# A change to a kernel

A Trainium2 kernel in raw Bass. Each change is traced through the code before it is run; then its result is given, and at the end why.

## The inputs

From the reference program:

~~~python
D_MODEL = 1024
BATCH = 1
SEQ = 512
DEPTH = 2
GRID_W = 64
CTX_LEN = 256
HG_HEADS = 4
HG_DK = 128
HG_DV = 128
HG_WIDTH = HG_HEADS * HG_DK
HG_VWIDTH = HG_HEADS * HG_DV
F_MIN = 1e-30
RET_HEADS = 4
RET_DK = 128
RET_DV = 256
RET_QK = RET_HEADS * RET_DK
RET_V = RET_HEADS * RET_DV
ROPE_BASE = 10000.0
CHUNK = 64
N_GROUPS = 4
EXPERTS_PER_GROUP = 8
N_EXPERTS = N_GROUPS * EXPERTS_PER_GROUP
TOP_K = 2
D_EXPERT = 256
MOE_BLOCK = 128
N_MOD = 6
EPS = 1e-6
IN_SIZES = (HG_WIDTH, HG_WIDTH, HG_WIDTH, HG_VWIDTH, HG_VWIDTH, RET_QK, RET_QK, RET_V, RET_V, D_MODEL, D_MODEL)
D_IN = sum(IN_SIZES)
IN_SPLITS = tuple(int(s) for s in np.cumsum(IN_SIZES)[:-1])
kernel_name = 'hybrid_hgrn2_retention_hmoe_block'
_drawn_inputs = setup_inputs
def setup_inputs(seed: int = 0) -> dict:
    key = jax.random.key(seed)
    ks = jax.random.split(key, 26)
    f32 = jnp.float32
    d = D_MODEL
    def nrm(k, shape, scale):
        return jax.random.normal(k, shape, f32) * scale
    base_decay_logit = jnp.asarray(np.log(2.0 ** (5 + np.arange(RET_HEADS)) - 1.0), f32)
    return {
        'x': nrm(ks[0], (BATCH, SEQ, d), 1.0),
        'c': nrm(ks[1], (BATCH, d), 1.0),
        'ctx': nrm(ks[2], (BATCH, CTX_LEN, d), 1.0),
        'c_ctx': nrm(ks[3], (d,), 1.0),
        'w_mod': nrm(ks[4], (DEPTH, d, N_MOD * d), 0.5 * d ** -0.5),
        'b_mod': nrm(ks[5], (DEPTH, N_MOD * d), 0.02),
        'norm_mix_w': 1.0 + nrm(ks[6], (DEPTH, d), 0.05),
        'norm_ffn_w': 1.0 + nrm(ks[7], (DEPTH, d), 0.05),
        'w_in': nrm(ks[8], (DEPTH, d, D_IN), d ** -0.5),
        'hgrn_lb_logits': nrm(ks[9], (2, DEPTH, HG_WIDTH), 1.0),
        'hgrn_norm_w': 1.0 + nrm(ks[10], (DEPTH, HG_VWIDTH), 0.05),
        'ret_decay_logit': base_decay_logit + nrm(ks[11], (DEPTH, 2, RET_HEADS), 0.1),
        'ret_gn_w': 1.0 + nrm(ks[12], (DEPTH, RET_V), 0.05),
        'w_o_hgrn': nrm(ks[13], (DEPTH, HG_VWIDTH, d), HG_VWIDTH ** -0.5),
        'w_o_ret': nrm(ks[14], (DEPTH, RET_V, d), RET_V ** -0.5),
        'w_out': nrm(ks[15], (DEPTH, d, d), d ** -0.5),
        'router_group_w': nrm(ks[16], (DEPTH, d, N_GROUPS), d ** -0.5),
        'router_group_b': nrm(ks[17], (DEPTH, N_GROUPS), 0.01),
        'router_expert_w': nrm(ks[18], (DEPTH, d, N_EXPERTS), d ** -0.5),
        'router_expert_b': nrm(ks[19], (DEPTH, N_EXPERTS), 0.01),
        'expert_w_gate': nrm(ks[20], (DEPTH, N_EXPERTS, d, D_EXPERT), d ** -0.5),
        'expert_w_up': nrm(ks[21], (DEPTH, N_EXPERTS, d, D_EXPERT), d ** -0.5),
        'expert_w_down': nrm(ks[22], (DEPTH, N_EXPERTS, D_EXPERT, d), D_EXPERT ** -0.5),
        'final_norm_w': 1.0 + nrm(ks[23], (d,), 0.05),
    }
def setup_inputs(seed=0):
    import zlib
    import numpy as np
    out = dict(_drawn_inputs(seed))
    spreads = {}
    factors = {'hgrn_lb_logits': 6.256,
     'hgrn_norm_w': 4.887,
     'ret_gn_w': 4.771,
     'router_group_b': 45.223,
     'router_expert_b': 22.775,
     'norm_ffn_w': 2.721}
    for name, (base, spread) in spreads.items():
        noise = np.random.default_rng([zlib.crc32(name.encode()), seed]).standard_normal(out[name].shape)
        drawn = base * np.exp(spread * noise) if base else spread * noise
        out[name] = jnp.asarray(drawn.astype(out[name].dtype))
    for name, factor in factors.items():
        out[name] = (out[name] * factor).astype(out[name].dtype)
    return out
~~~

## The kernel

This version passes the check below. Parts that the changes do not touch are left out, as marked.

~~~python
from contextlib import ExitStack
import concourse.bass as bass
from concourse import mybir
F32 = mybir.dt.float32
F32R = mybir.dt.float32r
BF16 = mybir.dt.bfloat16
I32 = mybir.dt.int32
U32 = mybir.dt.uint32
ALU = mybir.AluOpType
ACT = mybir.ActivationFunctionType
AX = mybir.AxisListType
P = 128
D = 1024
KD = D // P
LAT, CTX = 512, 256
TOK = CTX + LAT
TT = TOK // P
DEPTH = 2
SEG = ((0, CTX, 1), (CTX, TOK, 0))
HEADS = 4
# ... lines 21 to 26 stand in the diff
EPS = 1e-6
F_MIN = 1e-30
QSCALE = float(P) ** -0.5
NG, NPG = 4, 8
NE = NG * NPG
DE = 256
BLK = 128
TOPK = 2
NBMAX = NE + TOPK * TOK // BLK
NBMAX += NBMAX % 2
CAP = NBMAX * BLK
MC = P + NBMAX * NE + NE + NBMAX + P + TT + 1
XW = TOK + P
GROUPS = [("ff", 512, 0), ("fb", 1024, 0), ("q", 0, 0), ("v", 1536, 1), ("g", 2048, 0),
          ("rq", 2560, 0), ("rk", 3072, 0), ("rv0", 3584, 1), ("rv1", 4096, 1), ("rg0", 4608, 0), ("rg1", 5120, 0),
          ("ga0", 5632, 0), ("ga1", 6144, 0), ("gb0", 6656, 0), ("gb1", 7168, 0)]
NHG = 5
TILES = [(g, m) for g, (_, _, tm) in enumerate(GROUPS) for m in range(4)]
# ... lines 45 to 53 left out
NMOD = 6 * D // 512
USES = NMOD + len(GROUPS) + 4
V_BMOD, V_MIX, V_FFN, V_HGN, V_GN, V_FIN, V_RB, V_LB, V_N = 0, 48, 56, 64, 68, 76, 84, 85, 101
PER_LAYER = {}
for _n, _names in (
        (NMOD, "mod_mm mod_ev"), (len(TILES), "proj_mm proj_ev"), (len(TILES) + 16, "whi wlo"), (HEADS * TT, "rghi rglo"), (KD, "mhi mlo"), (KD, "y_mm y_ev out_mm sq_mix sq_ffn"),
        (16 * 12, "vec_ld"), (1, "final_vec idx0 plan slots vec_mm modT_mm ms_mix ms_ffn rstd_mix rstd_ffn lg_mm lgT Lg_mm rank_mm amod"),
        (16 * STEPS // 2, "spill0 spill1"), (16, "rot_ld x_spill x_back wohg mc_ld idx_clr idxs"), (HEADS, "hgate oT_mm hr"), (16, "rg_ld dist_ld"),
# ... lines 62 to 65 left out
        (2 * HEADS, "rot_mm rot"), (2, "Mb gd"), (3, "gx"), (1, "onehot idx_mm idxs"), (TT, "yc yp"), (3, "pre pre_a"), (4 * HEADS, "dt"), (4 * TT, "m8"),
# ... lines 67 to 73 left out
def ntile(L):
    return len(tiles(L))
def segs(L):
    return SEG if L < DEPTH - 1 else SEG[1:]
def silent(L, u):
    return L == DEPTH - 1 and u % NPART == 0
def spoken(L, u):
    return sum(not silent(L, v) for v in range(u))
# ... lines 82 to 86 left out
def build(nc, a):
    with ExitStack() as ctx:
# ... lines 89 to 91 left out
        def sem(name):
            if name not in sems:
                sems[name] = ctx.enter_context(nc.semaphore(name))
            return sems[name]
        def after(name, L, n):
            return sem(name), L * PER_LAYER.get(name, 0) + n
# ... lines 98 to 118 left out
        arena = sb("arena", [P, AR])
# ... lines 120 to 137 left out
        E = ar(15360, 8 * PART, a=8)
        QL = ar(17408, 7 * PART, a=7)
        KL = ar(19200, 7 * PART, a=7)
        Pc = ar(20992, 4 * (C + 1), a=4)
        ff = ar(21252, PART)
        kk = sb("kk", [P, 2, PART])
# ... lines 144 to 149 left out
        S = ar(22924, 3 * P, a=3)
# ... lines 151 to 182 left out
        tri, jm = mc[:, 0:P], mc[:, P:P + NBMAX * NE].rearrange("p (j e) -> p j e", e=NE)
        io = mc[:, P + NBMAX * NE:P + NBMAX * NE + NE]
        jrow = mc[:, P + NBMAX * NE + NE:MC - P - TT - 1]
# ... lines 186 to 196 left out
        OB = ar(15104, 3 * TOPK * TT * NBMAX // 2).bitcast(BF16).rearrange("p (c a b) -> p c a b", c=3, a=TOPK * TT)
        idxs = sb("idxs", [P, NBMAX], I32)
        idxc = sb("idxc", [P, 2], I32)
        ebi = sb("ebi", [1, NBMAX + 2], I32)
        ps = ctx.enter_context(nc.psum_tensor("ps", [P, 8, 512], F32))
# ... lines 202 to 212 left out
        def uses(L):
            out = [a["w_mod"][L][:, g * 512:(g + 1) * 512] for g in range(NMOD)]
# ... lines 215 to 217 left out
        def used(L, n):
            if n < NMOD:
                return after("mod_mm", L, n + 1)
            n -= NMOD
# ... lines 222 to 245 left out
        def ret_gate(dve, L, i):
            h, t = divmod(i, ntile(L))
# ... lines 248 to 256 left out
        def split_weights(L, q):
            return (L * USES + NMOD + len(GROUPS) + q // 4) % 2, slice((q % 4) * P, (q % 4 + 1) * P)
        block = ctx.enter_context(nc.Block())
        @block.sync
        def _(sp):
# ... lines 262 to 273 left out
            def weights(L, i, b, which, e=None):
                if e is None:
                    e = sp.value_load(ebi[0:1, bass.ds(2 * i + b, 1)], min_val=0, max_val=NE - 1)
# ... lines 277 to 285 left out
                        dst = w[:, 0:4096].rearrange("p (k n) -> p k n", k=8)[:, :, o:o + 256]
                        src = a[n][L].rearrange("e (p k) n -> e p k n", k=8)[sel].rearrange("e p k n -> (e p) k n")
                        sp.dma_start(dst, src).then_inc(sem(f"wgu{b}_{L}"), 16)
                else:
                    src = a["expert_w_down"][L].rearrange("e (p k) n -> e p (k n)", k=2)[sel].rearrange("e p n -> (e p) n")
                    sp.dma_start(w[:, 4096:6144], src).then_inc(sem(f"wd{b}_{L}"), 16)
            def vectors(L):
                vl = sem("vec_ld")
                for r, x in ((V_BMOD, a["b_mod"][L]), (V_MIX, a["norm_mix_w"][L]), (V_FFN, a["norm_ffn_w"][L]),
                             (V_HGN, a["hgrn_norm_w"][L]), (V_GN, a["ret_gn_w"][L]), (V_FIN, a["final_norm_w"])):
                    x = x.rearrange("(k p) -> k p", p=P)
                    sp.dma_start(vrow[r:r + x.shape[0], :], x).then_inc(vl, 16)
                sp.dma_start(vrow[V_LB:V_LB + 16, :], a["hgrn_lb_logits"].rearrange("d l (h p) -> (d l h) p", p=P)).then_inc(vl, 16)
                sp.dma_start(vrow[V_RB:V_RB + 1, 0:NG], a["router_group_b"][L:L + 1, :]).then_inc(vl, 16)
                sp.dma_start(vrow[V_RB:V_RB + 1, NG:NG + NE], a["router_expert_b"][L:L + 1, :]).then_inc(vl, 16)
                sp.dma_start(dec[:, 0, :], a["ret_decay_logit"][L].rearrange("d h -> (d h)").partition_broadcast(P)).then_inc(vl, 16)
                sp.dma_start(wrt[:, :, 0:NG], a["router_group_w"][L].rearrange("(k p) n -> p k n", p=P)).then_inc(vl, 16)
# ... lines 303 to 309 stand in the diff
                            sp.wait_ge(sem("x_cp"), KD)
                        sp.dma_start(xsp, xT[:]).then_inc(sem("x_spill"), 16)
                    fill(L * USES + n + 2)
            sp.dma_start(cst[:], a["cst"]).then_inc(sem("cst_ld"), 16)
            sp.dma_start(ccrow[0:8, :], a["c"].rearrange("a (k p) -> (a k) p", p=P)).then_inc(sem("cst_ld"), 16)
            sp.dma_start(ccrow[8:16, :], a["c_ctx"].rearrange("(k p) -> k p", p=P)).then_inc(sem("cst_ld"), 16)
            fill(0)
            sp.dma_start(xrow[:, 0:2, :], a["ctx"][0].rearrange("(t p) d -> p t d", p=P)).then_inc(sem("x_ld"), 16)
            sp.dma_start(xrow[:, 2:6, :], a["x"][0].rearrange("(t p) d -> p t d", p=P)).then_inc(sem("x_ld"), 16)
            fill(1)
            sp.wait_ge(sem("init"), 1)
            vectors(0)
            for L in range(DEPTH):
                base = L * USES
                if L == 0:
                    modulation_weights(0)
                for k, (g, m) in enumerate(TILES):
# ... lines 327 to 339 left out
                    if k + 1 == len(TILES) or TILES[k + 1][0] != g:
                        fill(base + NMOD + g + 2)
# ... lines 342 to 357 left out
                for h in range(2, HEADS):
                    sp.wait_ge(*after("pv_mm", L, ntile(L) * (h - 1)))
                    head_load(L, h)
                sp.wait_ge(*after("rg_done", L, HEADS * ntile(L)))
                for m in range(KD):
# ... lines 363 to 366 left out
                    if m in (3, 7):
                        fill(base + NMOD + len(GROUPS) + (0 if m == 3 else 1) + 2)
                sp.wait_ge(*after("y_mm", L, KD))
                sp.dma_start(xT[:], xsp).then_inc(sem("x_back"), 16)
                fill(base + NMOD + len(GROUPS) + 2 + 2)
                fill(base + NMOD + len(GROUPS) + 3 + 2)
# ... lines 373 to 379 left out
                sp.wait_ge(*after("plan", L, 1))
                npairs = sp.value_load(ebi[0:1, NBMAX:NBMAX + 1], min_val=NE // 2, max_val=NBMAX // 2)
                last = sp.value_load(ebi[0:1, NBMAX + 1:NBMAX + 2], min_val=NE - 2, max_val=NBMAX - 2)
# ... lines 383 to 389 left out
                with sp.Fori(1, npairs) as i:
# ... lines 391 to 408 left out
        def _(pe):
# ... lines 410 to 414 left out
            def modulation(L, g):
# ... lines 416 to 421 left out
                mm.then_inc(sem("mod_mm"), 1)
# ... lines 423 to 439 left out
            for L in range(DEPTH):
                if L == 0:
                    for g in range(1, NMOD):
# ... lines 443 to 445 left out
                pe.wait_ge(*after("mod_ev", L, NMOD))
# ... lines 447 to 450 left out
                def head_transposes(h):
                    pe.wait_ge(*after("on", L, ntile(L) * (h + 1)))
# ... lines 453 to 455 left out
                def unit_products(u):
                    h, d, n, part = unit(u)
                    quiet = silent(L, u)
# ... lines 459 to 467 left out
                    for p_ in range(2):
# ... lines 469 to 474 left out
                        pe.transpose(ps[:, 6, 0:P], KL[:, kslot, p * P:(p + 1) * P], ident).then_inc(sem("kT_mm"), 1)
                        if not quiet:
                            if qo:
                                pe.wait_ge(*after("sc_ev", L, qo))
                            for j in range(2):
                                c0 = p * P + j * C
                                for l in range(LEVELS):
                                    pe.matmul(ps[j * C:(j + 1) * C, 4, l * C:(l + 1) * C], KL[:, lk + l, c0:c0 + C],
                                              QL[:, lq + l, c0:c0 + C], start=True, stop=True)
                                mm = pe.matmul(ps[j * C:(j + 1) * C, 4, 6 * C:7 * C], kk[:, u % 2, c0:c0 + C],
# ... lines 485 to 500 left out
                            c = n * 4 + 2 * p_ + j_
                            pe.matmul(ps[j * C:(j + 1) * C, 5, 0:P], scT[j * C:(j + 1) * C, :],
                                      hv[j * C:(j + 1) * C, tt, h * P:(h + 1) * P], start=True, stop=False)
                            pe.wait_ge(*after("S", L, HEADS_S(u, 2 * p_ + j_)))
                            mm = pe.matmul(ps[j * C:(j + 1) * C, 5, 0:P], QL[:, qslot, p * P + j * C:p * P + (j + 1) * C],
                                           S[:, c % 3, :], start=False, stop=True)
                        mm.then_inc(sem("o_mmh"), 1)
                pieces = iter(())
                for k, (g, m) in enumerate(TILES):
                    name, _, tm = GROUPS[g]
                    pe.wait_ge(*after("wlo", L, 4 * g + (2 * (m // 2) + 2 if tm else m + 1)))
                    b = 2 * (k % 2)
                    if k >= 2:
                        pe.wait_ge(*after("proj_ev", L, k - 1))
                    wl, wh = wlo[:, (L * USES + NMOD + g) % 2], whi
                    if tm:
                        cols = slice(256 * (m // 2), 256 * (m // 2) + 256)
                        for t in range(3):
# ... lines 519 to 525 stand in the diff
                                mm = pe.matmul(out, hlo[:, k8, rows], wh[:, k8, cols], start=False, stop=k8 == KD - 1)
                    else:
                        cols = slice(m * P, (m + 1) * P)
                        T = SEG[bool(tile_start(L, name)):]
# ... lines 530 to 536 stand in the diff
                            mm = seg_mm(b, wl[:, k8, cols], hhi[:, k8, :], False, k8 == KD - 1, T)
                    mm.then_inc(sem("proj_mm"), 1)
                    st = k - TILES_HG
                    if st in UNIT_AT:
                        for _piece in pieces:
                            pass
                        pieces = unit_products(UNIT_AT[st])
                        next(pieces)
                for _piece in pieces:
                    pass
                pe.wait_ge(*after("rot_ld", L, 16))
                pe.wait_ge(*after("proj_ev", L, len(TILES)))
                def swapped(h):
                    pe.wait_ge(*after(f"rqkv{h % 2}", L, 48 * (h // 2 + 1)))
                    if h:
                        pe.wait_ge(*after("rsc_ev", L, nscore(L) * h))
                    for i in range(2):
# ... lines 554 to 556 left out
                for h in range(HEADS):
# ... lines 558 to 565 left out
                    for t in tiles(L):
                        i = ntile(L) * h + t - first_tile(L)
# ... lines 568 to 584 left out
                ret_transposes(pe, L, HEADS * ntile(L) - 1)
                wohg = hT[:].rearrange("p k t -> p (k t)")[:, 0:4096].rearrange("p (k n) -> p k n", k=4)
                pe.wait_ge(*after("wohg", L, 16))
                pe.wait_ge(*after("rg_done", L, HEADS * ntile(L)))
                pe.wait_ge(*after("rglo", L, HEADS * ntile(L)))
# ... lines 590 to 636 left out
                nt = ntile(L)
# ... lines 638 to 647 left out
                for n in range(TOPK * nt):
                    mm = pe.matmul(ps[:, 3, 0:2 * NBMAX], OP[:, n, :], OB[:, 1:3, n, :], start=n == 0, stop=n == TOPK * nt - 1)
                mm.then_inc(sem("idx_mm"), 1)
                pe.wait_ge(*after("plan", L, 1))
                pe.wait_ge(*after("hstg", L, ntile(L)))
                npairs = pe.value_load(ebi[0:1, NBMAX:NBMAX + 1], min_val=NE // 2, max_val=NBMAX // 2)
                last = pe.value_load(ebi[0:1, NBMAX + 1:NBMAX + 2], min_val=NE - 2, max_val=NBMAX - 2)
# ... lines 655 to 694 left out
                with pe.Fori(2, npairs) as i:
                    blocks(2 * i - 2, 16 * i, i)
                blocks(last, 16 * npairs)
                if L + 1 < DEPTH:
                    reg_wait(pe, sem(f"yev_a{L}"), 2 * npairs)
                    reg_wait(pe, sem(f"yev_v{L}"), 2 * npairs)
# ... lines 701 to 713 left out
                if L + 1 < DEPTH:
                    for g in range(2 + ntile(L), NMOD):
# ... lines 716 to 726 left out
        def _(act):
            chain = [0]
            def link(ins):
                chain[0] += 1
                ins.then_inc(sem("act_chain"), 1)
                act.wait_ge(sem("act_chain"), chain[0])
# ... lines 733 to 753 left out
            def modulation_row(L, g):
                act.wait_ge(*after("mod_mm", L, g + 1))
                act.activation(mrow[0:2, g * 512:(g + 1) * 512], ps[0:2, 4 + g % 2, :], ACT.Copy).then_inc(sem("mod_ev"), 1)
# ... lines 757 to 761 left out
            for L in range(DEPTH):
                if L == 0:
                    for g in range(NMOD):
                        modulation_row(0, g)
# ... lines 766 to 772 left out
                if L:
                    act.wait_ge(*after("x_end", L - 1, KD * ntile(L - 1)))
                norm_squares("_mix", L, sq=squares)
                def weights_high(q):
                    g, m = divmod(q, 4)
                    if m == 0:
                        ring_ready(act, L, NMOD + g)
                    w = ring[:, (L * USES + NMOD + g) % 2, :, m * P:(m + 1) * P]
# ... lines 781 to 797 left out
                def unit_exp(u):
                    act.wait_ge(*after("dd", L, u + 1))
                    e = E[:, 0:8:7, :] if silent(L, u) else E
# ... lines 801 to 809 left out
                for k, (g, m) in enumerate(TILES):
# ... lines 811 to 813 left out
                    if st == 0:
                        if L == 0:
                            act.wait_ge(sem("yclr"), 16 * (NBMAX - NE))
# ... lines 817 to 847 left out
                def gated_high(i):
                    h, t = divmod(i, ntile(L))
# ... lines 850 to 853 left out
                def quarter_high(q):
                    slot, cols = split_weights(L, q)
                    if q % 4 == 0:
                        ring_ready(act, L, NMOD + len(GROUPS) + q // 4)
# ... lines 858 to 873 left out
                for h in range(HEADS):
                    for i in range(ntile(L) * h, ntile(L) * (h + 1)):
                        if h + 1 < HEADS and i == ntile(L) * h + 2:
# ... lines 877 to 883 left out
                        if h == HEADS - 1 and i % ntile(L) < 4:
                            quarter_high(i % ntile(L))
                gated_high(HEADS * ntile(L) - 1)
# ... lines 887 to 908 left out
                act.activation(ro[:, 0:ntile(L) * 4], ro[:, 0:ntile(L) * 4], ACT.Exp).then_inc(sem("gx"), 1)
                act.activation(ro[:, 32:32 + ntile(L)], ro[:, 32:32 + ntile(L)], ACT.Exp).then_inc(sem("gx"), 1)
                act.wait_ge(*after("plan", L, 1))
                npairs = act.value_load(ebi[0:1, NBMAX:NBMAX + 1], min_val=NE // 2, max_val=NBMAX // 2)
                last = act.value_load(ebi[0:1, NBMAX + 1:NBMAX + 2], min_val=NE - 2, max_val=NBMAX - 2)
# ... lines 914 to 921 left out
                    for b in range(2):
                        if not first:
                            reg_wait(act, sem(f"hid{L}"), j0)
                        reg_wait(act, sem(f"g_mm{L}"), j0 + b + 1)
                        act.activation(sg[b], ps[:, 2 + b, 0:DE], ACT.Silu).then_inc(sem(f"sg{L}"), 1)
                    for b in range(2):
                        if i is not None:
                            gathered(i, b)
                        if not first:
                            reg_wait(act, sem(f"yst{b}_{L}"), nth, 16)
                        reg_wait(act, sem(f"d_mm{L}"), j0 + b + 1)
                        act.activation(YB[b][:, 0:512], ps[:, 5, :], ACT.Copy).then_inc(sem(f"yev_a{L}"), 1)
                for b in range(2):
                    gathered(0, b)
                blocks(0, 0, 1)
                with act.Fori(2, npairs) as i:
                    blocks(2 * i - 2, 16 * i - 16, i)
# ... lines 939 to 946 stand in the diff
                    act.wait_ge(*after("gx", L, 3))
                    if i >= 2:
# ... lines 949 to 957 stand in the diff
            norm_rstd("_ffn", DEPTH, CTX)
            for t in range(LAT // P):
                act.wait_ge(*after("hrow_mm", DEPTH - 1, LAT // P + t + 1))
                if t >= 2:
                    act.wait_ge(*after(f"hrow{t % 2}", DEPTH - 1, 16 * (LAT // P // 2 + t // 2)))
                act.activation(hstg[t % 2], pair(4 + 2 * (t % 2)), ACT.Copy).then_inc(sem("hstg"), 1)
        @block.vector
        def _(dve):
            chain = [0]
            def link(ins):
                chain[0] += 1
                ins.then_inc(sem("dve_chain"), 1)
                dve.wait_ge(sem("dve_chain"), chain[0])
            def norm_scale(tag, L, w, T=SEG):
                dve.wait_ge(*after(f"rstd{tag}", L, 1))
                for m in range(KD):
                    for s0, s1, s in T:
                        dve.scalar_tensor_tensor(out=hT[:, m, s0:s1], in0=xT[:, m, s0:s1], scalar=w(m, s),
                                                 in1=rstd[:, s0:s1], op0=ALU.mult, op1=ALU.mult).then_inc(sem(f"hm{tag}"), 1)
            dve.memset(eps[:], EPS).then_inc(sem("dve_chain"), 1)
# ... lines 978 to 983 left out
            for L in range(DEPTH):
# ... lines 985 to 995 left out
                link(dve.tensor_tensor(lb, l0, l1, ALU.add))
# ... lines 997 to 999 left out
                else:
                    link(dve.tensor_tensor(l0, l0, om, ALU.mult))
                    link(dve.tensor_tensor(l1, l1, om, ALU.mult))
                    link(dve.tensor_tensor(lb, l0, l1, ALU.add))
                    link(dve.tensor_tensor(lb, lb, l0, ALU.subtract))
                    link(dve.tensor_scalar(lb, lb, 0.0, 1.0 - 1e-6, ALU.max, ALU.min))
                link(dve.tensor_scalar(om, lb, -1.0, 1.0, ALU.mult, ALU.add))
                link(dve.tensor_scalar(dec[:, 2, :], dec[:, 0, :], 0.0, None, ALU.min))
                link(dve.tensor_tensor(dec[:, 3, :], dec[:, 2, :], dec[:, 1, :], ALU.subtract))
                link(dve.tensor_scalar(dec[:, 4, 0:4], dec[:, 3, 0:4], float(CTX), None, ALU.mult))
                link(dve.tensor_scalar(dec[:, 4, 4:8], dec[:, 3, 4:8], float(LAT), None, ALU.mult))
                link(dve.tensor_scalar(dec[:, 5, :], dec[:, 3, :], -1.0, None, ALU.mult))
                dve.wait_ge(*after("modT_mm", L, 1))
                link(dve.tensor_tensor(modT[:], ps[:, 6, 0:96].rearrange("p (j s) -> p j s", s=2),
                                       vec[:, V_BMOD:V_BMOD + 48].unsqueeze(2).to_broadcast([P, 48, 2]), ALU.add))
                for i, (v0, sc) in enumerate(((V_MIX, 1), (V_FFN, 4))):
                    link(dve.tensor_scalar(amod[:, i], modT[:, sc * 8:sc * 8 + 8, :], 1.0, None, ALU.add))
                    ins = dve.tensor_tensor(amod[:, i], amod[:, i], vec[:, v0:v0 + 8].unsqueeze(2).to_broadcast([P, 8, 2]), ALU.mult)
# ... lines 1018 to 1022 left out
                def weights_low(q):
                    g, m = divmod(q, 4)
                    slot, cols = (L * USES + NMOD + g) % 2, slice(m * P, (m + 1) * P)
# ... lines 1026 to 1030 left out
                for m in range(KD + 1):
# ... lines 1032 to 1035 left out
                    if m:
                        for n, (s0, s1, s) in enumerate(SEG):
                            dve.wait_ge(*after("h_mix", L, 2 * m - 1 + n))
                            dve.scalar_tensor_tensor(out=hlo[:, m - 1, s0:s1], in0=hT[:, m - 1, s0:s1], scalar=modT[:, m - 1, s:s + 1],
                                                     in1=hhi[:, m - 1, s0:s1].bitcast(F32), op0=ALU.add, op1=ALU.subtract).then_inc(sem("hlo"), 1)
# ... lines 1041 to 1043 left out
                def forget(u):
                    h, d, n, part = unit(u)
                    x = sig[d][:, h, part * PART:(part + 1) * PART]
                    lb, om = lbm[:, 2, d * 4 + h:d * 4 + h + 1], lbm[:, 3, d * 4 + h:d * 4 + h + 1]
                    k_ = kk[:, u % 2, :]
                    dve.tensor_scalar(k_, x, -1.0, 1.0, ALU.mult, ALU.add).then_inc(sem("k1"), 1)
                    link(dve.tensor_scalar(ff, x, om, lb, ALU.mult, ALU.add))
# ... lines 1051 to 1053 left out
                def differences(u):
# ... lines 1055 to 1057 left out
                    link(dve.tensor_tensor_scan(Pc.rearrange("p c t -> p (c t)"), keep.rearrange("p c t -> p (c t)"),
                                                gg.rearrange("p c t -> p (c t)"), 0.0, ALU.mult, ALU.add))
# ... lines 1060 to 1062 left out
                    for l in range(0 if silent(L, u) else LEVELS):
                        w = C >> l
                        n_ = C // w
                        x = Pc[:, :, off:off + C].rearrange("p c (n w) -> p c n w", w=w)
                        mid = Pc[:, :, w // 2:C:w].unsqueeze(3).to_broadcast([P, 4, n_, w // 2])
                        e = E[:, 1 + l, :].rearrange("p (c n w) -> p c n w", c=4, w=w)
                        dve.tensor_tensor(e[:, :, :, w // 2:w], x[:, :, :, w // 2:w], mid, ALU.subtract)
                        dve.tensor_tensor(e[:, :, :, 0:w // 2], mid, x[:, :, :, 0:w // 2], ALU.subtract)
                    last = Pc[:, :, C:C + 1].to_broadcast([P, 4, C])
                    e = [E[:, i, :].rearrange("p (c t) -> p c t", t=C) for i in (0, 7)]
                    dve.tensor_copy(e[0], Pc[:, :, off:off + C])
                    dve.tensor_tensor(e[1], last, Pc[:, :, off:off + C], ALU.subtract).then_inc(sem("dd"), 1)
                def queries(u):
                    h, d, n, part = unit(u)
                    dve.wait_ge(*after("ee", L, u + 1))
                    x = E[:, 0, C - 1:PART:C] if d == 0 else E[:, 7, 0:PART:C]
                    if u:
                        dve.wait_ge(*after("S", L, HEADS_S(u - 1, 4)))
# ... lines 1081 to 1086 stand in the diff
                def keys(u, p_):
                    h, d, n, part = unit(u)
                    if n == 0 and p_ == 0:
                        if u:
                            dve.wait_ge(*after("S", L, 13 * (2 * h + d)))
                        dve.memset(S[:, 0, :], 0.0).then_inc(sem("S"), 1)
                    dve.wait_ge(*after("kT_mm", L, 2 * u + p_ + 1))
                    if 2 * u + p_:
                        dve.wait_ge(*after("pS_mm", L, 2 * u + p_))
                    dve.tensor_copy(kTs, ps[:, 6, 0:P]).then_inc(sem("kT"), 1)
                def outputs(u, p_):
                    h, d, n, part = unit(u)
                    quiet = silent(L, u)
                    p = p_ if d == 0 else 1 - p_
                    tt = part * 2 + p
                    q = 2 * u + p_
                    qo = 2 * spoken(L, u) + p_
                    if not quiet:
# ... lines 1105 to 1108 left out
                        dve.tensor_reduce(scT, msk.rearrange("p l t -> p t l"), AX.X, ALU.add).then_inc(sem("scT"), 1)
                    dve.wait_ge(*after("dcy", L, u + 1))
                    dve.wait_ge(*after("pS_mm", L, q + 1))
                    for j_ in range(2):
# ... lines 1113 to 1115 left out
                        dve.scalar_tensor_tensor(out=S[:, (c + 1) % 3, :], in0=S[:, c % 3, :], scalar=dcy[:, 2 * p + j:2 * p + j + 1],
                                                 in1=ps[:, 7 - j, P:2 * P], op0=ALU.mult, op1=ALU.add).then_inc(sem("S"), 1)
# ... lines 1118 to 1122 left out
                    else:
                        dve.tensor_tensor(oacc[:, tt, :], ps[:, 5, 0:P], oacc[:, tt, :], ALU.add).then_inc(sem("o_evh"), 1)
                def rotate(h):
                    dve.wait_ge(*after(f"rqkv{h % 2}", L, 48 * (h // 2 + 1)))
                    dve.wait_ge(*after("rot_ld", L, 16))
                    for i in range(2):
# ... lines 1129 to 1134 left out
                        dve.tensor_tensor(x, x, rtmp, ALU.add).then_inc(sem("rot"), 1)
# ... lines 1136 to 1172 left out
                def tables(h):
                    dve.wait_ge(*after("dt", L, 4 * (h + 1)))
                    link(dve.tensor_tensor(Wd, Wd, wtmp, ALU.mult))
                    link(dve.tensor_tensor(Wd[:, 384:512], Wd[:, 384:512], ident, ALU.add))
                    link(dve.tensor_tensor(Dc, Dc, dtmp, ALU.add))
# ... lines 1178 to 1181 left out
                for h in range(HEADS):
                    def scores(n):
# ... lines 1184 to 1189 left out
                        if h:
                            dve.wait_ge(*after("pv_mm", L, ntile(L) * h))
# ... lines 1192 to 1207 left out
                    for i in range(ntile(L) * h, ntile(L) * (h + 1)):
# ... lines 1209 to 1213 left out
                        if h + 1 < HEADS and i == ntile(L) * h + 2:
                            rotate(h + 1)
                        if h + 1 < HEADS and i == ntile(L) * h + 3:
                            tables(h + 1)
                        if h == HEADS - 1 and 1 <= i % ntile(L) < 4:
                            quarter_low(i % ntile(L) - 1)
                ret_gate(dve, L, HEADS * ntile(L) - 1)
                quarter_low(3)
                t0 = first_tile(L) * P
                for m in range(KD):
# ... lines 1224 to 1231 left out
                    dve.tensor_tensor(y, y, ytmp[:, t0:TOK], ALU.add).then_inc(sem("y_ev"), 1)
                    quarter_low(m + 4)
                dve.wait_ge(*after("x_back", L, 16))
                for m in range(KD):
                    dve.wait_ge(*after("out_mm", L, m + 1))
                    for s0, s1, s in segs(L):
                        dve.scalar_tensor_tensor(out=xT[:, m, s0:s1], in0=tokens(2 * (m % 2))[:, s0:s1], scalar=modT[:, 16 + m, s:s + 1],
                                                 in1=xT[:, m, s0:s1], op0=ALU.mult, op1=ALU.add).then_inc(sem("x_mid"), 1)
# ... lines 1240 to 1244 left out
                nt = ntile(L)
                link(dve.tensor_copy(Lg[:, 0:nt], ps[:, 1, 0:nt * 36].rearrange("p (t e) -> p t e", e=36)))
                def r_(off, n, **kw):
                    v = ro[:, off:off + n]
                    return v.rearrange("p (a b) -> p a b", **kw) if kw else v
                gx, d21 = r_(0, NG * nt, a=nt), r_(32, nt)
                pad, mx8, mx8e = r_(64, 8 * nt, a=nt), r_(112, 8 * nt, a=nt), r_(160, 8 * nt, a=nt)
                ein = r_(208, NPG * nt, a=nt)
                gs, grp, e12, w12 = r_(352, nt), r_(360, nt), r_(368, 2 * nt, a=2), r_(380, 2 * nt, a=2)
                tmp4 = r_(400, nt * NE)
                O1, O2 = r_(600, nt * NE, a=nt), r_(800, nt * NE, a=nt)
                rank, cnt = r_(1000, nt * NE, a=nt), r_(1192, NE)
                nb, inc, bs = r_(1224, NE), r_(1256, NE), r_(1288, NE)
                rk, bb, rj, t6 = r_(1320, 2 * nt, a=2), r_(1332, 2 * nt, a=2), r_(1344, 2 * nt, a=2), r_(1356, 2 * nt, a=2)
                one32 = r_(1370, NE)
                sl = r_(1410, 2 * nt, a=2)
                ebf = r_(1440, NBMAX + 2)
# ... lines 1262 to 1269 left out
                dve.tensor_tensor(gx, Lg[:, 0:nt, 0:NG], mx8[:, :, 0:1].to_broadcast([P, nt, NG]), ALU.subtract).then_inc(sem("gd"), 1)
                dve.wait_ge(*after("m8", L, 2 * nt))
                link(dve.tensor_copy(grp, u8[:, 0:nt, 0]))
                link(dve.tensor_tensor(r_(400, nt * NG, a=nt), io[:, 0:NG].unsqueeze(1).to_broadcast([P, nt, NG]),
                                       grp.unsqueeze(2).to_broadcast([P, nt, NG]), ALU.is_equal))
                for g in range(NG):
                    oh = r_(400, nt * NG, a=nt)[:, :, g:g + 1].to_broadcast([P, nt, NPG])
                    dst = ein if g == 0 else r_(440, nt * NPG, a=nt)
                    link(dve.tensor_tensor(dst, Lg[:, 0:nt, NG + g * NPG:NG + (g + 1) * NPG], oh, ALU.mult))
                    if g:
                        link(dve.tensor_tensor(ein, ein, r_(440, nt * NPG, a=nt), ALU.add))
# ... lines 1281 to 1288 left out
                link(dve.tensor_scalar(t6[:, 0, :], grp, float(NPG), None, ALU.mult))
                link(dve.tensor_tensor(e12, e12, t6[:, 0:1, :].to_broadcast([P, 2, nt]), ALU.add))
                for i, O in enumerate((O1, O2)):
                    link(dve.tensor_tensor(O, io.unsqueeze(1).to_broadcast([P, nt, NE]),
                                           e12[:, i, :].unsqueeze(2).to_broadcast([P, nt, NE]), ALU.is_equal))
                dve.tensor_tensor(Mb[:, 0:nt], O1, O2, ALU.add).then_inc(sem("Mb"), 1)
# ... lines 1295 to 1301 left out
                for n in range(1, nt):
                    link(dve.tensor_scalar(bs, cnt, float(n * BLK), None, ALU.is_gt))
                    link(dve.tensor_tensor(nb, nb, bs, ALU.add))
                link(dve.tensor_tensor_scan(inc, one32, nb, 0.0, ALU.mult, ALU.add))
                link(dve.tensor_tensor(bs, inc, nb, ALU.subtract))
                for i, O in enumerate((O1, O2)):
                    for dst, tab in ((rk, rank), (bb, bs.unsqueeze(1).to_broadcast([P, nt, NE]))):
                        t4 = tmp4.rearrange("p (a b) -> p a b", a=nt)
                        link(dve.tensor_tensor(t4, O, tab, ALU.mult))
                        link(dve.tensor_reduce(dst[:, i, :], t4, AX.X, ALU.add))
                link(dve.tensor_scalar(rj, rk, float(BLK), None, ALU.is_ge))
                for n in range(2, nt):
                    link(dve.tensor_scalar(t6, rk, float(n * BLK), None, ALU.is_ge))
                    link(dve.tensor_tensor(rj, rj, t6, ALU.add))
                link(dve.tensor_tensor(bb, bb, rj, ALU.add))
                link(dve.tensor_scalar(rj, rj, float(-BLK), None, ALU.mult))
                link(dve.tensor_tensor(rk, rk, rj, ALU.add))
                R2, B2 = [x.rearrange("p a b -> p (a b)").unsqueeze(2) for x in (rk, bb)]
                n2 = TOPK * nt
                link(dve.tensor_tensor(OB[:, 0, 0:n2, :], jrow.unsqueeze(1).to_broadcast([P, n2, NBMAX]),
                                       B2.to_broadcast([P, n2, NBMAX]), ALU.is_equal))
                link(dve.tensor_tensor(OP[:, 0:n2, :], prow.unsqueeze(1).to_broadcast([P, n2, P]), R2.to_broadcast([P, n2, P]),
                                       ALU.is_equal))
                link(dve.tensor_scalar(OB[:, 1, 0:n2, :], OB[:, 0, 0:n2, :], pcol, None, ALU.mult))
                for i in range(TOPK):
                    ob = [OB[:, c, i * nt:(i + 1) * nt, :] for c in (0, 2)]
                    ins = dve.tensor_tensor(ob[1], ob[0], tnum[:, first_tile(L):TT].unsqueeze(2).to_broadcast([P, nt, NBMAX]), ALU.mult)
                    if i:
# ... lines 1330 to 1335 stand in the diff
                    link(dve.tensor_tensor(jt, jm[:, c0:c0 + n2, :], inc.unsqueeze(1).to_broadcast([P, n2, NE]), ALU.is_ge))
                    link(dve.tensor_reduce(ebf[:, c0:c0 + n2], jt, AX.X, ALU.add))
                link(dve.tensor_scalar(ebf[:, 0:NBMAX], ebf[:, 0:NBMAX], float(NE - 1), None, ALU.min))
                hb = r_(2204, NBMAX)
                link(dve.tensor_tensor(hb, jrow, inc[:, NE - 1:NE].to_broadcast([P, NBMAX]), ALU.is_lt))
# ... lines 1341 to 1350 stand in the diff
                dve.wait_ge(*after("gx", L, 2))
                link(dve.tensor_reduce(gs, gx, AX.X, ALU.add))
                link(dve.tensor_scalar(w12[:, 0, :], d21, 1.0, None, ALU.add))
                link(dve.tensor_tensor(gs, gs, w12[:, 0, :], ALU.mult))
                link(dve.reciprocal(w12[:, 0, :], gs))
                dve.tensor_tensor(w12[:, 1, :], w12[:, 0, :], d21, ALU.mult).then_inc(sem("gx"), 1)
                npairs = dve.value_load(ebi[0:1, NBMAX:NBMAX + 1], min_val=NE // 2, max_val=NBMAX // 2)
                last = dve.value_load(ebi[0:1, NBMAX + 1:NBMAX + 2], min_val=NE - 2, max_val=NBMAX - 2)
                def gathered(i, b):
                    j = 2 * i + b
                    if not isinstance(i, int) or i:
                        reg_wait(dve, sem(f"g_mm{L}"), j - 1)
                    reg_wait(dve, sem(f"xt_mm{L}"), j + 1)
                    dve.tensor_copy(XT[b][:, 4:8, :], ps[:, 1, :].rearrange("p (k t) -> p k t", k=4)).then_inc(sem(f"xt_v{L}"), 1)
                def blocks(j0, nth, i=None):
                    first = isinstance(j0, int) and j0 == 0
                    def hidden(b):
# ... lines 1368 to 1386 left out
                with dve.Fori(2, npairs) as i:
                    blocks(2 * i - 2, 16 * i - 16, i)
                blocks(last, last * 8)
                for t in tiles(L):
# ... lines 1391 to 1395 left out
                    dve.scalar_tensor_tensor(out=XB[t % 2], in0=y[:, D:2 * D], scalar=w12[:, 1, i:i + 1], in1=XB[t % 2],
                                             op0=ALU.mult, op1=ALU.add).then_inc(sem("yc"), 1)
                    dve.wait_ge(*after("yc_mm", L, i + 1))
                    for m in range(KD):
                        x = xT[:, m, t * P:(t + 1) * P]
                        dve.scalar_tensor_tensor(out=x, in0=pair(2 * (t % 2))[:, m * P:(m + 1) * P], scalar=modT[:, 40 + m, s:s + 1],
                                                 in1=x, op0=ALU.mult, op1=ALU.add).then_inc(sem("x_end"), 1)
                dve.wait_ge(*after("x_end", L, KD * ntile(L)))
            dve.wait_ge(*after("rstd_ffn", DEPTH, 1))
            for m in range(KD):
                for s0, s1, s in SEG[1:]:
                    dve.scalar_tensor_tensor(out=hT[:, m, s0:s1], in0=xT[:, m, s0:s1], scalar=vec[:, V_FIN + m:V_FIN + m + 1],
                                             in1=rstd[:, s0:s1], op0=ALU.mult, op1=ALU.mult).then_inc(sem("h_fin"), 1)
        @block.gpsimd
        def _(pool):
            def after_wait(s, v, c=1):
                pool.wait_ge(s, v)
                pool.tensor_tensor(nil[:, c:c + 1], nil[:, 0:1], nil[:, 0:1], ALU.add)
# ... lines 1414 to 1419 stand in the diff
                for u in range(UNITS):
                    h, d, n, part = unit(u)
                    pool.wait_ge(*after("ee", L, u + 1))
# ... lines 1423 to 1429 stand in the diff
                    h, t = divmod(i, ntile(L))
                    t += first_tile(L)
                    at = slice(2 * h, 2 * h + 2), slice(t * P, (t + 1) * P)
                    pool.wait_ge(*after("rghi", L, i + 1))
                    pool.tensor_tensor(rglo[:, at[0], at[1]], rgate[:, at[0], at[1]], hhi[:, at[0], at[1]].bitcast(F32),
                                       ALU.subtract).then_inc(sem("rglo"), 1)
                s0 = first_tile(L) * P
                for m in range(KD):
                    pool.wait_ge(*after("mhi", L, m + 1))
                    pool.tensor_tensor(mlo[:, m, s0:TOK], merged[:, m, s0:TOK], mhi(m)[:, s0:TOK].bitcast(F32),
                                       ALU.subtract).then_inc(sem("mlo"), 1)
# ... lines 1441 to 1447 stand in the diff
                        if not isinstance(i, int):
                            reg_wait(pool, sem(f"xt_mm{L}"), j - 1)
                        pool.tensor_copy(idxc[:, b:b + 1], idxs[:, bass.ds(j, 1)]).then_inc(sem(f"idxc{L}"), 1)
                        after_wait(sem(f"idxc{L}"), j + 1)
                        pool.indirect_dma_start(
# ... lines 1453 to 1458 stand in the diff
                for b in range(2):
                    after_wait(sem(f"yst{b}_{L}"), 16 * npairs, 2 + b)
                for t in tiles(L):
                    n = t - first_tile(L)
                    if n >= 2:
                        pool.wait_ge(*after("yc", L, n - 1))
                    for i in range(2):
                        pool.indirect_dma_start(
                            out=WE[t % 2][:, i * D:(i + 1) * D], out_offset=None, in_=yrow,
                            in_offset=bass.IndirectOffsetOnAxis(ap=slots[:, i, n:n + 1], axis=0)).then_inc(sem(f"yg{t % 2}"), 16)
def HEADS_S(u, n):
    scan, part = divmod(u, NPART)
    return 13 * scan + 1 + 4 * part + n
SCORES = [(s, CTX, TOK) for s in range(0, TOK, P)] + [(s, 0, CTX) for s in range(0, CTX, P)]
PT_AT = [sum(q1 - q0 for _, q0, q1 in SCORES[:n]) for n in range(len(SCORES))]
def nscore(L):
    return len(SCORES) if L < DEPTH - 1 else len(SCORES) - CTX // P
# ... lines 1476 to 1480 left out
def tables():
# ... lines 1482 to 1513 left out
    mc[:, P:P + NBMAX * NE] = np.repeat(np.arange(NBMAX), NE)[None, :]
    mc[:, P + NBMAX * NE:P + NBMAX * NE + NE] = np.arange(NE)[None, :]
    mc[:, P + NBMAX * NE + NE:MC - P - TT - 1] = np.arange(NBMAX)[None, :]
# ... lines 1517 to 1536 left out
~~~

## The check

Each version is built for the chip and then run in the instruction-level simulator with its race detector on. The run must end, and the outputs must be finite and agree with the reference within bounds. A version can fail by a data race, a semaphore race, a deadlock, NaN or inf, wrong values, a read of memory that it has not written, or a refusal by the build. The simulator fills memory that was never written with NaN and refuses most reads of bytes that still belong to an earlier tile.

## Change 1, to the kernel above

~~~diff
--- before.py
+++ after.py
@@ -21,6 +21,7 @@
 DV = 256
 C = 64
 LEVELS = 6
+KPOOL = 5
 PART = 256
 NPART = TOK // PART
 UNITS = HEADS * 2 * NPART
@@ -303,7 +304,7 @@
                 sp.dma_start(wrt[:, :, NG:NG + NE], a["router_expert_w"][L].rearrange("(k p) n -> p k n", p=P)).then_inc(vl, 16)
             def modulation_weights(L):
                 for n in range(NMOD):
-                    if n == NMOD - 3:
+                    if n == NMOD - 1:
                         if L:
                             sp.wait_ge(*after("x_end", L - 1, KD * ntile(L - 1)))
                         else:
@@ -519,7 +520,7 @@
                             rows = slice((3 * (m % 2) + t) * P, (3 * (m % 2) + t + 1) * P)
                             out = tokens(b)[:, t * 256:(t + 1) * 256]
                             for k8 in range(KD):
-                                if t * KD + k8 in (3, 7, 11, 15, 19):
+                                if t * KD + k8 in (3, 9, 15, 21):
                                     next(pieces, None)
                                 pe.matmul(out, hhi[:, k8, rows], wh[:, k8, cols], start=k8 == 0, stop=False)
                                 pe.matmul(out, hhi[:, k8, rows], wl[:, k8, cols], start=False, stop=False)
@@ -530,7 +531,7 @@
                         for k8 in range(KD):
                             if k == 0:
                                 pe.wait_ge(*after("hlo", L, 2 * (k8 + 1)))
-                            if k8 in (1, 3, 4, 5, 7):
+                            if k8 in (1, 3, 5, 7):
                                 next(pieces, None)
                             seg_mm(b, wh[:, k8, cols], hhi[:, k8, :], k8 == 0, False, T)
                             seg_mm(b, wh[:, k8, cols], hlo[:, k8, :], False, False, T)
@@ -939,8 +940,7 @@
                 blocks(last, last * 8)
                 table[0] = "silu"
                 if L + 1 < DEPTH:
-                    for g in range(2):
-                        modulation_row(L + 1, g)
+                    modulation_row(L + 1, 0)
                 for i in range(ntile(L)):
                     t = i + first_tile(L)
                     act.wait_ge(*after(f"yg{t % 2}", L, 32 * (i // 2 + 1)))
@@ -949,9 +949,9 @@
                         act.wait_ge(*after("yc_mm", L, i - 1))
                     act.activation(XB[t % 2], WE[t % 2][:, 0:D], ACT.Identity, scale=ro[:, 380 + i:381 + i]).then_inc(sem("yp"), 1)
                     if L + 1 < DEPTH:
-                        modulation_row(L + 1, 2 + i)
+                        modulation_row(L + 1, 1 + i)
                 if L + 1 < DEPTH:
-                    for g in range(2 + ntile(L), NMOD):
+                    for g in range(1 + ntile(L), NMOD):
                         modulation_row(L + 1, g)
             act.wait_ge(*after("x_end", DEPTH - 1, KD * ntile(DEPTH - 1)))
             norm_squares("_ffn", DEPTH, CTX)
@@ -1081,6 +1081,9 @@
                     dve.tensor_copy(dcy[:], x).then_inc(sem("dcy"), 1)
                     if silent(L, u):
                         return
+                    dve.wait_ge(*after("k", L, u + 1))
+                    dve.tensor_tensor(KL[:, KPOOL:7, :], E[:, 1 - d + KPOOL:8 - d, :],
+                                      kk[:, u % 2, :].unsqueeze(1).to_broadcast([P, 7 - KPOOL, PART]), ALU.mult)
                     q = hq[:, h, part * PART:(part + 1) * PART].unsqueeze(1).to_broadcast([P, 7, PART])
                     dve.scalar_tensor_tensor(out=QL, in0=E[:, d:d + 7, :], scalar=QSCALE, in1=q, op0=ALU.mult,
                                              op1=ALU.mult).then_inc(sem("ql"), 1)
@@ -1330,6 +1333,10 @@
                         ins.then_inc(sem("onehot"), 1)
                     else:
                         link(ins)
+                dve.wait_ge(*after("idx_mm", L, 1))
+                link(dve.tensor_copy(r_(400, NBMAX), ps[:, 3, 0:NBMAX]))
+                dve.scalar_tensor_tensor(out=idxs[:], in0=ps[:, 3, NBMAX:2 * NBMAX], scalar=float(P), in1=r_(400, NBMAX),
+                                         op0=ALU.mult, op1=ALU.add).then_inc(sem("idxs"), 1)
                 for c0 in range(0, NBMAX, NBMAX // 2):
                     n2 = NBMAX // 2
                     jt = r_(1500, n2 * NE, a=n2)
@@ -1341,10 +1348,6 @@
                 link(dve.tensor_reduce(ebf[:, NBMAX:NBMAX + 1], hb[:, 0:NBMAX:2], AX.X, ALU.add))
                 link(dve.tensor_scalar(ebf[:, NBMAX + 1:NBMAX + 2], ebf[:, NBMAX:NBMAX + 1], 2.0, -2.0, ALU.mult, ALU.add))
                 dve.tensor_copy(ebi[0:1, :], ebf[0:1, :]).then_inc(sem("plan"), 1)
-                dve.wait_ge(*after("idx_mm", L, 1))
-                link(dve.tensor_copy(r_(1500, NBMAX), ps[:, 3, 0:NBMAX]))
-                dve.scalar_tensor_tensor(out=idxs[:], in0=ps[:, 3, NBMAX:2 * NBMAX], scalar=float(P), in1=r_(1500, NBMAX),
-                                         op0=ALU.mult, op1=ALU.add).then_inc(sem("idxs"), 1)
                 link(dve.tensor_scalar(t6, bb, float(BLK), None, ALU.mult))
                 link(dve.tensor_tensor(sl, t6, rk, ALU.add))
                 dve.tensor_copy(slots[:, :, 0:nt], sl).then_inc(sem("slots"), 1)
@@ -1414,6 +1417,7 @@
             pool.memset(nil[:], 0.0).then_inc(sem("clr"), 1)
             pool.memset(zeros, 0.0).then_inc(sem("clr"), 1)
             pool.wait_ge(sem("clr"), 2)
+            pool.wait_ge(*after("mod_mm", 0, NMOD - 1))
             for j in range(NE, NBMAX):
                 pool.dma_start(yrow[j * BLK:(j + 1) * BLK, :], zeros).then_inc(sem("yclr"), 16)
             for L in range(DEPTH):
@@ -1423,7 +1427,7 @@
                     pool.wait_ge(*after("k", L, u + 1))
                     if u:
                         pool.wait_ge(*(after("pS_mm", L, 2 * u) if silent(L, u - 1) else after("o_mmh", L, 2 * spoken(L, u))))
-                    i0, i1 = (0, 7) if not silent(L, u) else (6, 7) if d == 0 else (0, 1)
+                    i0, i1 = (0, KPOOL) if not silent(L, u) else (6, 7) if d == 0 else (0, 1)
                     pool.tensor_tensor(KL[:, i0:i1, :], E[:, 1 - d + i0:1 - d + i1, :], kk[:, u % 2, :].unsqueeze(1).to_broadcast([P, i1 - i0, PART]),
                                        ALU.mult).then_inc(sem("kl"), 1)
                 for i in range(HEADS * ntile(L)):
@@ -1441,7 +1445,6 @@
                 pool.wait_ge(*after("idxs", L, 1))
                 for i in range(2):
                     pool.wait_ge(*after(f"hrow{i}", L, 16 * (ntile(L) // 2)))
-                npairs = pool.value_load(ebi[0:1, NBMAX:NBMAX + 1], min_val=NE // 2, max_val=NBMAX // 2)
                 def blocks(i):
                     for b in range(2):
                         j = 2 * i + b
@@ -1453,6 +1456,8 @@
                             out=XB[b], out_offset=None, in_=hrow,
                             in_offset=bass.IndirectOffsetOnAxis(ap=idxc[:, b:b + 1].bitcast(U32), axis=0)).then_inc(sem(f"xg{b}_{L}"), 16)
                 blocks(0)
+                pool.wait_ge(*after("plan", L, 1))
+                npairs = pool.value_load(ebi[0:1, NBMAX:NBMAX + 1], min_val=NE // 2, max_val=NBMAX // 2)
                 with pool.Fori(1, npairs) as i:
                     blocks(i)
                 pool.wait_ge(*after("slots", L, 1))
~~~

### Trace

1. The hunks, in order.
   - `KPOOL = 5` is a new constant.
   - The SP `xT` spill moves from `n == NMOD - 3` to `NMOD - 1`.
   - PE pulls four pieces per token-major or feature-major stretch where it pulled five.
   - ACT evacuates one modulation row before the combine loop instead of two. Row `1 + i` sits inside the loop and `1 + ntile(L)` onward after it (`mod_ev`, banks 4 and 5).
   - DVE `queries` writes `KL[:, 5:7]` from `E` and `kk` after a wait on `k`.
   - The `idxs` computation moves ahead of the plan computation, with temporary `r_(400, NBMAX)`.
   - Pool waits for `mod_mm` 11 before the `yclr` stores.
   - Pool writes `KL[:, 0:5]` in spoken units.
   - Pool's load of `npairs` moves after `blocks(0)`, behind a new wait on `plan`.

2. Spill. Do the fills deadlock against it? `fill(L*USES+n+2)` at n=9 and n=10 brings in uses 11 and 12. Use 12 replaces use 10, which needs `mod_mm` 11. At n=11 the wait is `x_cp` KD or `x_end`, then the spill, then use 13. Modulation products consume uses 0 to 11 only, and all of those are filled before the spill's wait. The earlier spill stood before fills 11 to 13, so less now hangs on `x_end`. The spill still precedes, on SP, the `x_back` load from `xsp`. No cycle is visible.

3. Pieces. Could a piece be lost? At each `UNIT_AT` step the old generator is drained by `for _piece in pieces: pass`, and again after the last tile. Fewer `next` calls only delay pieces. Could the delay block DVE? A tile k waits for `proj_ev` of tile k-2. A piece that slips one tile needs only evacuations of tiles two back, while the drain follows the current tile's matmuls without waiting for that tile's evacuation. TILES has 60 entries and there are 24 units after the HG tiles, so the spacing is one or two tiles. The DVE order around this is left out; the printed lines show no cycle.

4. ACT rows. With `ntile(0)`=6 the rows are 0; then 1 to 6; then 7 to 11. All twelve occur once, ascending. A row g waits for `mod_mm` g+1. The PE modulation loop still ends with `range(2 + ntile(L), NMOD)`, so PE runs one product ahead. Banks alternate as `4 + g % 2`, so product g needs row g-2 evacuated. Product 2 needs row 0, issued at once. Product 3 needs row 1, which follows `yp` 0 and needs only product 1. Middle: product 5 needs row 3, behind `yp` 2, which waits for `yc_mm` 1, an earlier PE instruction. Last trip: row 6 needs product 6, and PE issues it before its own last in-loop product. The combine products use banks 0 to 3 through `pair(2 * (t % 2))`. This closes.

5. KL operands. For d=0 the DVE source is `E[:, 6:8]`, for d=1 `E[:, 5:7]`. The target is `KL[:, 5:7]` and the broadcast count is 7-5=2. Pool's source is `E[:, 1:6]` or `E[:, 0:5]`, into 0:5. The union equals the old seven slots, with no overlap. All operands are in SBUF, legal for VectorE, and two SBUF tensor inputs both start at partition 0.

6. Does PE read KL slots 5 and 6 before DVE finishes? Pool's `kl` no longer covers slot 6, which d=0 transposes. The DVE write precedes the QL instruction that increments `ql`, on an in-order datapath, the same form as the `E` writes before `dd`. Between the KL transpose and the first product on QL the only printed wait is `sc_ev`. Any wait on `ql` that guards QL therefore stands before the transpose, in left-out lines. The existing QL read requires such a wait, so the transpose is behind it too.

7. Does DVE overwrite KL while PE reads unit u-1? `queries` first waits for `after("S", L, HEADS_S(u - 1, 4))`. The last S update of u-1 waits `pS_mm` 2u. That product needs the kT copy, hence the transposes, and follows the score products on PE; the Trainium skill's TensorE page states that MATMULs start and complete in program order. For u=5, `pS_mm` 10 covers both halves of unit 4. Pool's silent write to slot 6 or 0 before a spoken unit is covered by the same chain: `kl`, transpose, kT, `pS_mm`, S. The reverse, silent Pool write after a spoken DVE write, waits for `o_mmh`, which is behind `ql`. This closes.

8. `kk` and `E`. DVE waits `k` u+1 and `ee` u+1, the same pair Pool uses before reading both. `kk[:, u % 2]` is rewritten by `forget(u+2)` on DVE itself. At u=0 of layer 0, could `zeros` share these bytes? ACT waits all `yclr` counts at st==0, ahead of `ee`. The delay of the stores behind `mod_mm` 11 is not circular: those products need SP fills and ACT's row evacuations, none of which needs `yclr` or Pool. At layer 1, u=0 is silent and returns before the new write.

9. Index block. NBMAX = 32+12 = 44. `r_(400, 44)` covers 400 to 443, the former `tmp4`, whose last reduction is linked; O1 starts at 600. The copy is linked before its reader. PE issues `idx_mm` before its wait on `plan`, and DVE increments `onehot` before waiting `idx_mm`: no cycle. Bank 3 receives gate products later, which need gathered rows, hence `idxs`, hence the bank 3 read complete. `jt` runs 1500 to 2203 and `hb` starts at 2204.

10. Pool start. `idxs` no longer implies `plan`, so who orders `value_load(ebi...)`? The added `plan` wait stands directly before it. SP, PE and ACT have their own `plan` waits. `blocks(0)` uses Python integers and needs no register.

11. Can the earlier gather into `XB` hit bytes DVE still reads? The new overlap covers reads of `jm`, `jrow`, `inc` and writes of `ebf`, `jt`, `hb`. Other words of `ro` were already live beside the gather, since `w12` and `sl` were computed after `idxs`. `jm` and `jrow` in `mc` are newly exposed, and `mc` is loaded per layer, which hints at shared bytes. The placements of `XB` and `mc` are left out; no printed line shows them overlapping.

12. Weighing. The riskiest new access is the DVE write of `KL[:, 5:7]`, closed by the S wait before it and the `ql` increment after it. The remaining doubt is a data race between the early gather and `mc`, unsupported by printed lines. The forecast is that the version passes.

Verdict before the run: it passes the check (chance of passing: 77 in 100).

### Result

The version passed the check.

## Why change 1 passed

A near version failed with a data race:

~~~text
RaceCondition: Single-core race (core 0)
WRITE(arena) without proper synchronization with prior op READ(arena) which is DVE instruction #1327, but this WRITE is only synchronized with DVE instructions through #1326.
Prior Instruction I-16607 : DVE TensorScalarPtr wait:S[dve_chain]>=196 out=[dt.int32@idxs_set:[[44, 128], [1, 44]]] in=[dt.float32@ps_set+1580:[[4096, 128], [1, 44]], 128, dt.float32@arena_set+24252:[[29856, 128], [1, 44]]] op0=AluOpType.mult reverse0=False op1=AluOpType.add reverse1=False apply_transpose=False is_tensor_scalar_addr=False is_scalar_tensor_tensor=True is_tensor_tensor_scan=False negate_second_output=False  update:S[idxs]++1
[cut]
~~~

From that version to this one:

~~~diff
--- before.py
+++ after.py
@@ -1335,6 +1335,6 @@
                         link(ins)
                 dve.wait_ge(*after("idx_mm", L, 1))
-                link(dve.tensor_copy(r_(1500, NBMAX), ps[:, 3, 0:NBMAX]))
-                dve.scalar_tensor_tensor(out=idxs[:], in0=ps[:, 3, NBMAX:2 * NBMAX], scalar=float(P), in1=r_(1500, NBMAX),
+                link(dve.tensor_copy(r_(400, NBMAX), ps[:, 3, 0:NBMAX]))
+                dve.scalar_tensor_tensor(out=idxs[:], in0=ps[:, 3, NBMAX:2 * NBMAX], scalar=float(P), in1=r_(400, NBMAX),
                                          op0=ALU.mult, op1=ALU.add).then_inc(sem("idxs"), 1)
                 for c0 in range(0, NBMAX, NBMAX // 2):
~~~

The fragile place is the scratch of the moved index block. `scalar_tensor_tensor(out=idxs[:], ...)` reads it and increments `idxs`; it is not wrapped in `link`, so DVE never waits for it before the next instruction, `link(dve.tensor_tensor(jt, ...))`. `jt = r_(1500, n2 * NE, a=n2)` covers 22 × 32 = 704 words, 1500 to 2203.

The near version used `r_(1500, NBMAX)`, words 1500 to 1543, inside `jt`. The message names the reader: `update:S[idxs]++1`, PSUM offset 1580 = 3 × 512 + 44, arena input 24252. That is DVE #1327; the arena write is synchronized only through #1326. The writer is cut off and is likely the first `jt` write.

This version uses `r_(400, NBMAX)`, words 400 to 443. `jt`, `ebf` (from 1440), `hb` (from 2204), `t6` and `sl` all miss it. The earlier `tmp4` users are linked. The kernel before the change kept 1500 safely because all `jt` work came first and was linked, and the next writes after the reader went to 1356 and 1410.

The rule comes from the message: queue order alone does not clear a DVE write over an earlier DVE read. The Trainium skill's VectorE page measures stale data only for read-after-write, and says the next op waits for the pipe to empty, except that one that is not held starts earlier. Harm from the near version on a chip is not run.

The trace in hindsight. The forecast was right. Step 9 decided the point that the near version isolates: it placed 400 to 443 apart from `jt` at 1500 to 2203 and `hb` at 2204, and found the `tmp4` reduction linked. It did not say that the `idxs` instruction is unlinked with the `jt` write directly behind it, so the reason those ranges matter is missing. Steps 3, 4 and 6 rest on left-out lines: DVE's order around the units, PE's modulation products within the combine loop, and the guard on `ql`. Step 11 left open whether `XB` overlaps `mc`; the pass shows that the checker saw no race there, and no cycle or `KL` race either.

To carry over. When a block using scratch moves ahead of other work on the same engine, compare its scratch range with the next instructions' writes, and check whether its last reader is waited for on that engine.
